# A change to a kernel

A Trainium2 kernel in raw Bass. Each change is traced through the code before it is run; then its result is given, and at the end why.

## The inputs

From the reference program:

~~~python
D_MODEL = 1024
BATCH = 1
SEQ = 512
DEPTH = 2
N_MEM = 256
N_MIXERS = 2
N_GLA = (DEPTH + 1) // 2
N_CONV = DEPTH // 2
GLA_HEADS = 4
GLA_DK = 128
GLA_DV = 256
GLA_QK = GLA_HEADS * GLA_DK
GLA_V = GLA_HEADS * GLA_DV
GLA_GATE_RANK = 16
GLA_GATE_NORM = 16.0
GLA_CHUNK = 64
CONV_CH = D_MODEL
CONV_WIDTH = 31
MEM_HEADS = 4
MEM_DH = 128
MEM_W = MEM_HEADS * MEM_DH
D_FF = 2816
ALPHA = (2 * DEPTH) ** 0.25
BETA = (8 * DEPTH) ** -0.25
LN_EPS = 1e-5
RMS_EPS = 1e-6
GLA_IN = 2 * GLA_QK + 2 * GLA_V + GLA_GATE_RANK + MEM_W
GLA_OUT_IN = GLA_V + MEM_W
CONV_IN = 2 * CONV_CH + MEM_W
CONV_OUT_IN = CONV_CH + MEM_W
kernel_name = "hybrid_gla_conformer_deepnorm_memory"
_drawn_inputs = setup_inputs
def setup_inputs(seed: int = 0) -> dict:
    key = jax.random.key(seed)
    ks = jax.random.split(key, 20)
    nrm = lambda k, shape, s: jax.random.normal(k, shape, jnp.float32) * s
    return {
        "x": nrm(ks[0], (BATCH, SEQ, D_MODEL), 1.0),
        "mem": nrm(ks[1], (BATCH, N_MEM, D_MODEL), 1.0),
        "ln_g": 1.0 + nrm(ks[2], (DEPTH, 3, D_MODEL), 0.01),
        "ln_b": nrm(ks[3], (DEPTH, 3, D_MODEL), 0.01),
        "ffn1_w_gu": nrm(ks[4], (DEPTH, D_MODEL, 2 * D_FF), D_MODEL ** -0.5),
        "ffn1_w_down": nrm(ks[5], (DEPTH, D_FF, D_MODEL), BETA * D_FF ** -0.5),
        "ffn2_w_gu": nrm(ks[6], (DEPTH, D_MODEL, 2 * D_FF), D_MODEL ** -0.5),
        "ffn2_w_down": nrm(ks[7], (DEPTH, D_FF, D_MODEL), BETA * D_FF ** -0.5),
        "mem_w_kv": nrm(ks[8], (DEPTH, D_MODEL, 2 * MEM_W), D_MODEL ** -0.5),
        "gla_w_in": nrm(ks[9], (N_GLA, D_MODEL, GLA_IN), D_MODEL ** -0.5),
        "gla_w_gate2": nrm(ks[10], (N_GLA, GLA_GATE_RANK, GLA_QK), GLA_GATE_RANK ** -0.5),
        "gla_b_gate": nrm(ks[11], (N_GLA, GLA_QK), 0.01),
        "gla_g_onorm": 1.0 + nrm(ks[12], (N_GLA, GLA_DV), 0.01),
        "gla_w_out": nrm(ks[13], (N_GLA, GLA_OUT_IN, D_MODEL), BETA * GLA_OUT_IN ** -0.5),
        "conv_w_in": nrm(ks[14], (N_CONV, D_MODEL, CONV_IN), D_MODEL ** -0.5),
        "conv_w_dw": nrm(ks[15], (N_CONV, CONV_WIDTH, CONV_CH), CONV_WIDTH ** -0.5),
        "conv_b_dw": nrm(ks[16], (N_CONV, CONV_CH), 0.01),
        "conv_ln_g": 1.0 + nrm(ks[17], (N_CONV, CONV_CH), 0.01),
        "conv_ln_b": nrm(ks[18], (N_CONV, CONV_CH), 0.01),
        "conv_w_out": nrm(ks[19], (N_CONV, CONV_OUT_IN, D_MODEL), BETA * CONV_OUT_IN ** -0.5),
    }
def setup_inputs(seed=0):
    import zlib
    import numpy as np
    out = dict(_drawn_inputs(seed))
    spreads = {}
    factors = {'gla_w_gate2': 3.108,
     'gla_b_gate': 24.252,
     'gla_g_onorm': 55.629,
     'conv_b_dw': 8.0,
     'conv_ln_g': 53.668,
     'conv_ln_b': 54.165,
     'mem': 3.328,
     'mem_w_kv': 3.24}
    for name, (base, spread) in spreads.items():
        noise = np.random.default_rng([zlib.crc32(name.encode()), seed]).standard_normal(out[name].shape)
        drawn = base * np.exp(spread * noise) if base else spread * noise
        out[name] = __import__('jax').numpy.asarray(drawn.astype(out[name].dtype))
    for name, factor in factors.items():
        out[name] = (out[name] * factor).astype(out[name].dtype)
    return out
~~~

## The kernel

This version passes the check below. Parts that the changes do not touch are left out, as marked.

~~~python
from contextlib import ExitStack
import concourse.bass as bass
from concourse import mybir
ALU = mybir.AluOpType
ACT = mybir.ActivationFunctionType
F32 = mybir.dt.float32
F32R = mybir.dt.float32r
I32 = mybir.dt.int32
AX_X = mybir.AxisListType.X
P = 128
SEQ = 512
D = 1024
DK = D // P
TB = SEQ // P
NMEM = 256
MB = NMEM // P
FF = 2816
FK = FF // P
# ... lines 19 to 23 left out
WIDTH = 31
PAD = WIDTH - 1
# ... lines 26 to 29 left out
GATE_NORM = 16.0
# ... lines 31 to 41 left out
N_FFN = FK + 16
FFN_N = [8, 70, 108, 168]
GLA_N, GLA_OUT_N = 46, 62
CONV_N, CONV_OUT_N = 146, 160
DIAG_N = CONV_N + 10
# ... lines 47 to 50 left out
TAPS_K = [8, 8, 8, 7]
# ... lines 52 to 70 left out
def tokens(ln, h):
    return slice(0, SEQ) if HALVED[ln] == DK else slice(HALF * h, HALF * h + HALF)
def blocks(ln, h):
    return range(TB) if HALVED[ln] == DK else range(2 * h, 2 * h + 2)
RES_BASE = [0, 8, 24, 32, 40, 40, 56]
# ... lines 76 to 81 stand in the diff
        def views(*specs):
            got = []
            with ExitStack() as part:
                for n, (name, shape, dt) in enumerate(specs):
                    got.append(part.enter_context(nc.sbuf_tensor(name, shape, dt)))
            return got
        def sb(name, shape, dt=F32):
            return ctx.enter_context(nc.sbuf_tensor(name, shape, dt))
        w_tap_hi = sb("w_tap_hi", [P, 2 * WIDTH], F32R)
        w_tap_lo = sb("w_tap_lo", [P, 2 * WIDTH], F32R)
        tiny = sb("tiny", [P, 72])
        prm = sb("prm", [P, ROWS])
        w_dw = sb("w_dw", [P, DK * WIDTH])
        ident = sb("ident", [P, P])
# ... lines 96 to 98 left out
        align = sb("align", [P, ALIGN])
        xhi = sb("xhi", [P, DK, SEQ], F32R)
        xlo = sb("xlo", [P, DK, SEQ], F32R)
        u = sb("u", [P, DK, SEQ])
# ... lines 103 to 108 stand in the diff
        act_out = [scratch[:, 7, :], scratch[:, 8, :]]
        diag_rstd = rstd
        mean_sq, sq_mean, var, rs = tiny[:, 0:8], tiny[:, 8:12], tiny[:, 12:16], tiny[:, 16:20]
        rms_v, rms_r, minus_half = tiny[:, 20:36], tiny[:, 36:52], tiny[:, 52:68]
        row_max, neg_max, row_sum, inv_sum = (small[:, 4 * i:4 * i + 4] for i in range(4))
        xin, mem_in, mem_hi, mem_lo, kv_t, kv_v, rows_in, dw_in = views(
# ... lines 115 to 117 left out
            ("rows_in", [ROWS, P], F32), ("dw_in", [WIDTH, D], F32))
        h_hi, h_lo = views(("h_hi", [P, FK, SEQ], F32R), ("h_lo", [P, FK, SEQ], F32R))
        qkv, mo_hi_g, mo_lo_g, qm_g, bk, ke, v_tok = views(
# ... lines 121 to 123 left out
        _, states, att0 = views(
            ("q_k", [P, 8, SEQ], F32), ("states", [P, 2, 7, 256], F32), ("att0", [P, TB, P], F32))
        _, r_act, _, y_lo, y_hi = views(
            ("q_k2", [P, 8, SEQ], F32), ("r_act", [P, 8, SEQ], F32), ("mo_qm", [P, 12, SEQ], F32),
            ("y_lo", [P, 8, SEQ], F32R), ("y_hi", [P, 8, SEQ], F32R))
        conv_in, _, qm_c, mo_hi_c, mo_lo_c, kv_c, pp_c, c_lo, cin_hi, cin_lo = views(
# ... lines 130 to 133 left out
        c_hi, = views(("c_hi", [P, DK, SEQ], F32R))
# ... lines 135 to 146 left out
        bank = [ctx.enter_context(nc.psum_tensor(f"bank{i}", [P, SEQ], F32)) for i in range(8)]
        def mean_at(ln):
            return bank[6][:, :] if HALVED[ln] == DK else bank[5][:, HALF:SEQ]
        rows_loaded, mem_loaded, x_loaded, consts, gate_w_loaded = (
            sem(n) for n in ("rows_loaded", "mem_loaded", "x_loaded", "consts", "gate_w_loaded"))
        raw_loaded = [sem("raw_loaded0"), sem("raw_loaded1")]
        hi_ready, lo_ready, w_used = sem("hi_ready"), sem("lo_ready"), sem("w_used")
        tr_done, tr_evac = sem("tr_done"), sem("tr_evac")
        mem_hi_ready, mem_ready = sem("mem_hi_ready"), sem("mem_ready")
        kv_evac, kvv_done, kvv_evac, kv_stored, kv_loaded = (
            sem(n) for n in ("kv_evac", "kvv_done", "kvv_evac", "kv_stored", "kv_loaded"))
        silu_done, mul_done, h_hi_done, h_done = (
            sem(n) for n in ("silu_done", "mul_done", "h_hi_done", "h_done"))
        y_even, y_evac, res_done, u0_ready, u_acc, q_acc, sq_done = (
            sem(n) for n in ("y_even", "y_evac", "res_done", "u0_ready", "u_acc", "q_acc", "sq_done"))
        shift_mm, shift_ready, stats_mm, stat_step, var_ready, rs_ready, rstd_diag, mean_mm, rstd_mm = (
            sem(n) for n in ("shift_mm", "shift_ready", "stats_mm", "stat_step", "var_ready",
                             "rs_ready", "rstd_diag", "mean_mm", "rstd_mm"))
        y_half, u_half, sq_half, q_half = (sem(n) for n in ("y_half", "u_half", "sq_half", "q_half"))
        centred, normed, affine_done, x_hi_ready, x_ready = (
            sem(n) for n in ("centred", "normed", "affine_done", "x_hi_ready", "x_ready"))
        gla_evac, z_mm, gate_act, gate_chain, vt_mm, v_evac, exps, prods = (
            sem(n) for n in ("gla_evac", "z_mm", "gate_act", "gate_chain", "vt_mm", "v_evac",
                             "exps", "prods"))
        scores_mm, max_done, neg_max_done, p_exp, inv_done, p_norm, pt_mm, pt_evac, mo_mm, mo_hi_done, mo_done = (
            sem(n) for n in ("scores_mm", "max_done", "neg_max_done", "p_exp", "inv_done", "p_norm",
                             "pt_mm", "pt_evac", "mo_mm", "mo_hi_done", "mo_done"))
        kdt_mm, kdt_evac, att_mm, att_evac, ds_mm, state_done, o_mm, o_read, ss_done = (
            sem(n) for n in ("kdt_mm", "kdt_evac", "att_mm", "att_evac", "ds_mm", "state_done",
                             "o_mm", "o_read", "ss_done"))
        reset_done, att_clear = sem("reset_done"), sem("att_clear")
# ... lines 178 to 183 stand in the diff
        fin_mm, fin_act, fin_dve, out_stored = (sem(n) for n in ("fin_mm", "fin_act", "fin_dve", "out_stored"))
        block = ctx.enter_context(nc.Block())
        @block.sync
        def _(sp):
            def load(n, s, src, free=None):
                if not isinstance(n, int) or n >= 2:
                    sp.wait_ge(lo_ready, n - 1 if free is None else free)
                sp.dma_start(raw[:, s, 0:src.shape[1], 0:src.shape[2]], src).then_inc(raw_loaded[s], 16)
            def cols(w, c0, width=256):
                return w[:, :, bass.ds(c0, width)]
            def ffn(f):
                layer, which = divmod(f, 2)
# ... lines 196 to 215 stand in the diff
                load(n0 + 5, 1, cols(wa, 768))
                load(n0 + 6, 0, cols(wb, 512))
                load(n0 + 7, 1, cols(wb, 768))
            def load_parameters():
                r0 = 0
                for name, rows in (("ln_g", DEPTH * 3 * DK), ("ln_b", DEPTH * 3 * DK), ("conv_b_dw", DK),
# ... lines 222 to 225 left out
                    sp.dma_start(rows_in[r0:r0 + rows, :], src).then_inc(rows_loaded, 16)
                    r0 += rows
                sp.dma_start(dw_in[:, :], a["conv_w_dw"][0]).then_inc(rows_loaded, 16)
            sp.dma_start(mem_in[:, :, :], a["mem"][0].rearrange("(b p) d -> p b d", p=P)).then_inc(mem_loaded, 16)
            for layer in range(DEPTH):
                w = a["mem_w_kv"][layer].rearrange("(k p) n -> p k n", p=P)
                for c in range(4):
                    n = KV_N + 4 * layer + c
                    load(n, n % 2, cols(w, c * 256))
                    if n == 1:
                        sp.dma_start(xin[:, :, :], a["x"][0].rearrange("(b p) d -> p b d", p=P)).then_inc(x_loaded, 16)
# ... lines 237 to 240 left out
            load(n, 0, cols(w, 3088))
            load(n + 1, 1, cols(w, 3344, P))
            load(n + 2, 0, cols(w, 3072, P))
            load(n + 3, 1, cols(w, 3472, P))
            sp.wait_ge(x_ready, x_base(LN_FFN[0]) + DK)
            sp.wait_ge(kv_stored, 64)
            sp.dma_start(kv_of[0], kv_dram[0]).then_inc(kv_loaded, 16)
            with sp.Fori(0, 6) as i:
                load(n + 4 + 2 * i, 0, cols(w, i * 512))
                load(n + 5 + 2 * i, 1, cols(w, i * 512 + 256))
# ... lines 251 to 255 left out
            with sp.Fori(0, 2) as i:
                load(n + 2 * i, 0, cols(w, i * 256))
                load(n + 2 * i + 1, 1, cols(w, i * 256 + D))
            load(n + 4, 0, cols(w, 2 * D))
            load(n + 5, 1, cols(w, 2 * D + 256))
            sp.wait_ge(x_ready, x_base(LN_FFN[2]) + DK)
            sp.dma_start(kv_of[1], kv_dram[1]).then_inc(kv_loaded, 16)
            load(n + 6, 0, cols(w, 768))
# ... lines 264 to 269 stand in the diff
            for k in range(DK):
                sp.wait_ge(fin_act, k + 1)
                sp.dma_start(to[:, 0:2, k * P:(k + 1) * P], out_tok[:, k, 0:2, :]).then_inc(out_stored, 16)
            for k in range(DK):
                if k < 4:
                    sp.wait_ge(fin_dve, k + 1)
                else:
                    sp.wait_ge(fin_act, DK + k - 3)
                sp.dma_start(to[:, 2:4, k * P:(k + 1) * P], out_tok[:, k, 2:4, :]).then_inc(out_stored, 16)
            sp.wait_ge(out_stored, 16 * 2 * DK)
        @block.gpsimd
        def _(pool):
            def split_lo(n, s, kc=8, width=256, after_dve=False):
                pool.wait_ge(hi_ready, n + 1)
                if after_dve:
                    pool.wait_ge(lo_ready, n)
                nc.gpsimd.tensor_tensor(wlo[:, s, 0:kc, 0:width], raw[:, s, 0:kc, 0:width],
                                        whi[:, s, 0:kc, 0:width].bitcast(F32), ALU.subtract).then_inc(lo_ready, 1)
# ... lines 288 to 305 left out
            nc.gpsimd.memset(ident[:, :], 0.0).then_inc(consts, 1)
            pool.wait_ge(consts, 2)
            nc.gpsimd.affine_select(out=ident[:, :], in_=ident[:, :], compare_op=ALU.not_equal, fill=1.0,
                                    base=0, pattern=[[-1, P]], channel_multiplier=1).then_inc(consts, 1)
            nc.gpsimd.memset(minus_half, -0.5).then_inc(consts, 1)
            for k in range(DK):
                pool.wait_ge(mem_hi_ready, 2 * k + 2)
                nc.gpsimd.tensor_tensor(mem_lo[:, k, :], kv_t[:, 0, k, :],
                                        mem_hi[:, k, :].bitcast(F32), ALU.subtract).then_inc(mem_ready, 1)
            lo_of(0, range(DK), slice(0, SEQ), xlo, xhi)
# ... lines 316 to 321 stand in the diff
            m = att_mask.rearrange("p (b i) -> p b i", b=TB)
            nc.gpsimd.affine_select(out=m, in_=m, compare_op=ALU.is_ge, fill=0.0, base=0,
                                    pattern=[[0, TB], [1, P]], channel_multiplier=-1).then_inc(gla_masks, 1)
            pool.wait_ge(gla_masks, 2)
            nc.gpsimd.memset(m[0:CHUNK, :, CHUNK:P], 0.0).then_inc(gla_masks, 1)
            split_lo(GLA_N + 2, 0, 8, P, after_dve=True)
            split_lo(GLA_N + 3, 1, 8, P)
            with pool.Fori(0, 5) as i:
# ... lines 330 to 335 left out
            with pool.Fori(0, 2) as q:
# ... lines 337 to 352 left out
        def _(act):
            def split_hi(turn, s, kc=8, width=256, late=False):
# ... lines 355 to 357 left out
                if not isinstance(n, int) or n >= 2:
                    act.wait_ge(w_used, n - 1)
                loads = turn + 1 if not isinstance(turn, int) or n < DIAG_N else turn - 1
# ... lines 361 to 363 left out
                nc.scalar.copy(whi[:, s, 0:kc, 0:width], raw[:, s, 0:kc, 0:width]).then_inc(hi_ready, 1)
            def ffn_pair(f, i, nxt):
                t0 = FFN_N[f] // 2
                act.wait_ge(w_used, FFN_N[f] + 2 * i + 1)
                split_hi(t0 + i + 1, 0, 8 if nxt else DOWN_K[0], late=f == 3)
                for t in range(2):
                    if not isinstance(i, int) or f + i > 0:
                        act.wait_ge(h_done, FK * f + 2 * i)
                    nc.scalar.activation(act_out[t], bank[t][:, :], ACT.Silu).then_inc(silu_done, 1)
                act.wait_ge(w_used, FFN_N[f] + 2 * i + 2)
# ... lines 374 to 376 left out
                for t in range(2):
                    act.wait_ge(mul_done, FK * f + 2 * i + t + 1)
# ... lines 379 to 398 left out
            def shift_copy(ln, b=4):
                act.wait_ge(shift_mm, ln + 1)
                nc.scalar.activation(shift, bank[b][:, :], ACT.Copy, scale=1.0 / P).then_inc(shift_ready, 1)
            def down_pair(f, p):
                t0 = (FFN_N[f] + FK) // 2 + 2 * p
# ... lines 404 to 424 left out
            def affine(ln, h, ks, hi, g_row, b_row, func=ACT.Identity):
# ... lines 426 to 429 left out
                for k in ks:
                    act.wait_ge(normed, done + k + 1)
                    nc.scalar.activation(u[:, k, tok], u[:, k, tok], func, scale=prm[:, g_row + k:g_row + k + 1],
                                         bias=prm[:, b_row + k:b_row + k + 1]).then_inc(affine_done, 1)
                    if k > ks[0] and hi is not None:
                        rounded(k - 1)
                if hi is not None:
# ... lines 437 to 448 left out
            def ffn(f):
                ffn_pair(f, 0, True)
                with act.Fori(1, FK // 2 - 1) as i:
                    ffn_pair(f, i, True)
                ffn_pair(f, FK // 2 - 1, False)
                for p in range(4):
                    down_pair(f, p)
                if f < 3:
                    norm(LN_FFN[f], (FFN_N[f] + FK) // 2 + 8, P if f == 0 else 256)
            def exps_of(m, h):
# ... lines 459 to 463 left out
                for b in range(TB):
                    nc.scalar.activation(probs[:, b, :], bank[4 + b // 2][:, (b % 2) * 256:(b % 2) * 256 + 256],
                                         ACT.Exp, scale=MEM_SCALE, bias=neg_max[:, b:b + 1],
# ... lines 467 to 494 left out
            for n in range(8):
                act.wait_ge(w_used, n + 1)
# ... lines 497 to 503 left out
                if n == 2:
# ... lines 505 to 507 left out
                    nc.scalar.copy(w_dw[:, :], bank[5][:, 0:DK * WIDTH]).then_inc(tr_evac, 1)
                    act.wait_ge(tr_evac, DK + 2)
                    nc.scalar.copy(w_tap_hi[:, :], w_dw[:, PE_C * WIDTH:DK * WIDTH]).then_inc(tap_split, 1)
# ... lines 511 to 522 left out
            def step(j, kc=8, width=256):
                act.wait_ge(w_used, GLA_N + j + 1)
                split_hi(t0 + (j + 2) // 2, j % 2, kc, width)
            def gate(h):
# ... lines 527 to 531 left out
                nc.scalar.activation(exp_a, exp_a, ACT.Exp, scale=-1.0).then_inc(gate_act, 1)
                act.wait_ge(gate_act, 3 * h + 2)
                nc.scalar.activation(exp_a, exp_a, ACT.Ln, bias=1.0).then_inc(gate_act, 1)
            def decays(h):
# ... lines 536 to 539 left out
                nc.scalar.activation(exp_a, b_h, ACT.Exp, scale=1.0 / GATE_NORM).then_inc(exps, 1)
                nc.scalar.activation(exp_b, b_h, ACT.Exp, scale=-1.0 / GATE_NORM).then_inc(exps, 1)
                nc.scalar.activation(exp_last[:, h, :], bk[:, h, CHUNK - 1:SEQ:CHUNK], ACT.Exp,
                                     scale=1.0 / GATE_NORM).then_inc(exps, 1)
                act.wait_ge(prods, 4 * h + 2)
                nc.scalar.activation(exp_a, gate_t, ACT.Exp, scale=1.0 / GATE_NORM).then_inc(exps, 1)
# ... lines 546 to 559 left out
            for j in range(8):
                if j < 6:
                    step(4 + j)
                else:
                    act.wait_ge(w_used, GLA_N + 4 + j + 1)
# ... lines 565 to 607 left out
            out_proj(LN_GLA_OUT, GLA_OUT_N)
            ffn(1)
            ffn(2)
            t0 = CONV_N // 2
# ... lines 612 to 624 stand in the diff
            def sigmoids(i):
                if i:
                    act.wait_ge(glu_done, 2 * i)
                for t in range(2):
# ... lines 629 to 642 left out
            conv_step(7)
            sigmoids(2)
            mo_hi_copy(1, 0)
            exps_of(1, 1)
# ... lines 647 to 666 stand in the diff
            probs_back(1, 3)
            split_hi(CONV_OUT_N // 2, 1, A_K)
            for t in range(2):
                c = PE_C + t
# ... lines 671 to 696 left out
        def _(dve):
            def split_lo(n, s, kc=8, width=256):
                dve.wait_ge(hi_ready, n + 1)
                if not isinstance(n, int) or n:
                    dve.wait_ge(lo_ready, n)
                nc.vector.tensor_tensor(wlo[:, s, 0:kc, 0:width], raw[:, s, 0:kc, 0:width],
                                        whi[:, s, 0:kc, 0:width].bitcast(F32), ALU.subtract).then_inc(lo_ready, 1)
            def ffn_pair(f, i, nxt=True):
                split_lo(FFN_N[f] + 2 * i + 2, 0, 8 if nxt else DOWN_K[0])
                for t in range(2):
                    dve.wait_ge(w_used, FFN_N[f] + 2 * i + 2)
                    dve.wait_ge(silu_done, FK * f + 2 * i + t + 1)
                    nc.vector.tensor_tensor(act_out[t], act_out[t], bank[2 + t][:, :], ALU.mult).then_inc(mul_done, 1)
                split_lo(FFN_N[f] + 2 * i + 3, 1, 8 if nxt else DOWN_K[1])
                for t in range(2):
                    dve.wait_ge(h_hi_done, FK * f + 2 * i + t + 1)
# ... lines 713 to 736 left out
            def scaled_x(ln, d):
                res = RES_BASE[ln] + RES_PER[ln] * d
                src = u if RES_PER[ln] == 1 else xlo[:, :, :].bitcast(F32)
                if d == 0:
                    nc.vector.tensor_scalar(u[:, 0, :], src[:, 0, :], ALPHA, None, ALU.mult).then_inc(res_done, 1)
                else:
                    nc.vector.scalar_tensor_tensor(out=u[:, d, :], in0=src[:, d, :], scalar=ALPHA, in1=shift,
                                                   op0=ALU.mult, op1=ALU.subtract).then_inc(res_done, 1)
                if RES_PER[ln] == 2:
                    dve.wait_ge(res_done, res + 1)
                    nc.vector.scalar_tensor_tensor(out=u[:, d, :], in0=xhi[:, d, :].bitcast(F32), scalar=ALPHA,
                                                   in1=u[:, d, :], op0=ALU.mult, op1=ALU.add).then_inc(res_done, 1)
            def residual_pair(ln, p, n_used, coef, banks):
                for t in range(2):
# ... lines 751 to 757 left out
                    else:
                        dve.wait_ge(w_used, n_used)
                    nc.vector.scalar_tensor_tensor(out=u[:, d, :], in0=bank[banks[t]][:, :], scalar=coef, in1=u[:, d, :],
                                                   op0=ALU.mult, op1=ALU.add).then_inc(y_evac, 1)
# ... lines 762 to 766 left out
            def half_block(ln, h, d, n_used, coef, banks):
                tok, no = tokens(ln, h), half_no(ln, h, d)
                dve.wait_ge(res_done, RES_BASE[ln] + RES_PER[ln] * (d + 1))
                if h == 1 and d == 7:
                    dve.wait_ge(w_used, n_used)
                else:
                    dve.wait_ge(y_even, EVEN_BASE[ln] + 3 + 2 * h + d - 6 + 1)
                nc.vector.scalar_tensor_tensor(out=u[:, d, tok], in0=bank[banks[h][d % 2]][:, tok], scalar=coef,
                                               in1=u[:, d, tok], op0=ALU.mult, op1=ALU.add).then_inc(y_half, 1)
# ... lines 776 to 789 left out
            def norm_by_halves(ln, n_used, coef, banks, n, width=256):
# ... lines 791 to 797 left out
                half_block(ln, 1, 6, None, coef, banks)
                if n is not None:
                    split_lo(n, 0)
                half_block(ln, 1, 7, n_used, coef, banks)
                half_square(ln, 1, 6)
# ... lines 803 to 808 stand in the diff
                    if p < 3:
                        split_lo(n0 + 4 * p + 4, 0, DOWN_K[0])
                        residual_pair(ln, p, n0 + 4 * p + 4, 0.5, DOWN_BANKS[p])
                        split_lo(n0 + 4 * p + 5, 1, DOWN_K[1])
                norm_by_halves(ln, n0 + 16, 0.5, DOWN_BANKS[3], n0 + 16 if f < 3 else None, P if f == 0 else 256)
# ... lines 814 to 819 left out
            def diagonal(to, values, b):
                return nc.vector.tensor_scalar(to[:, b * P:(b + 1) * P], ident[:, :], values[:, b:b + 1], None, ALU.mult)
            def diagonals(to, values, done, bs=range(TB)):
                for b in bs:
                    last = diagonal(to, values, b)
                last.then_inc(done, 1)
            def norm(ln, h, n=None, width=256):
# ... lines 827 to 829 left out
                nc.vector.tensor_scalar(mean_sq[:, c0:c0 + 2 * nb], bank[5][:, c0:c0 + 2 * nb], 1.0 / D, None,
                                        ALU.mult).then_inc(stat_step, 1)
                dve.wait_ge(stat_step, 3 * unit + 1)
                nc.vector.tensor_tensor(sq_mean[:, part], mean_sq[:, c0:c0 + nb], mean_sq[:, c0:c0 + nb],
                                        ALU.mult).then_inc(stat_step, 1)
# ... lines 835 to 839 left out
                def centre(k):
                    nc.vector.scalar_tensor_tensor(out=u[:, k, tok], in0=mean_at(ln), scalar=-1.0 / D, in1=u[:, k, tok],
                                                   op0=ALU.mult, op1=ALU.add).then_inc(centred, 1)
                def scale(k):
                    dve.wait_ge(centred, DK * unit + k + 1)
                    nc.vector.tensor_tensor(u[:, k, tok], u[:, k, tok], bank[7][:, tok], ALU.mult).then_inc(normed, 1)
# ... lines 846 to 849 left out
                diagonals(diag_rstd, rs, rstd_diag, bs)
                if n is not None:
# ... lines 852 to 855 left out
                for k in range(DK):
                    scale(k)
            def ffn(f):
                ffn_pair(f, 0)
                with dve.Fori(1, FK // 2 - 1) as i:
                    ffn_pair(f, i)
                ffn_pair(f, FK // 2 - 1, False)
                residual_ffn(f, LN_FFN[f], FFN_N[f] + FK)
            def maxima(m, h):
# ... lines 865 to 871 left out
                nc.vector.tensor_scalar(neg_max, row_max, -MEM_SCALE, None, ALU.mult).then_inc(neg_max_done, 1)
            def normalise(m, h):
# ... lines 874 to 878 left out
                for b in range(TB):
                    nc.vector.tensor_scalar(probs[:, b, :], probs[:, b, :], inv_sum[:, b:b + 1], None,
                                            ALU.mult).then_inc(p_norm, 1)
# ... lines 882 to 888 left out
            def mo_lo_part(m, h):
# ... lines 890 to 899 left out
            def gate(h):
# ... lines 901 to 906 left out
                nc.vector.tensor_tensor_scan(bk[:, h, :], reset, gate_t, 0.0, ALU.mult, ALU.add).then_inc(gate_chain, 1)
            def decayed(h):
# ... lines 909 to 914 left out
                nc.vector.tensor_tensor(gate_t.rearrange("p (c s) -> p c s", s=CHUNK),
                                        b_h[:, :, CHUNK - 1:CHUNK].to_broadcast([P, NCH, CHUNK]), b_h,
                                        ALU.subtract).then_inc(prods, 1)
                dve.wait_ge(exps, 4 * h + 1)
                nc.vector.scalar_tensor_tensor(out=qkv[:, h, :], in0=qkv[:, h, :], scalar=GLA_SCALE, in1=exp_a,
                                               op0=ALU.mult, op1=ALU.mult).then_inc(prods, 1)
                dve.wait_ge(exps, 4 * h + 2)
                nc.vector.tensor_tensor(ke[:, h, :], qkv[:, 4 + h, :], exp_b, ALU.mult).then_inc(prods, 1)
                dve.wait_ge(exps, 4 * h + 4)
                nc.vector.tensor_tensor(qkv[:, 4 + h, :], qkv[:, 4 + h, :], exp_a, ALU.mult).then_inc(prods, 1)
# ... lines 925 to 927 left out
            for h in range(HEADS):
                maxima(0, h)
# ... lines 930 to 941 left out
                mo_lo_part(0, h)
# ... lines 943 to 954 left out
            for h in range(HEADS):
                s_h = states[:, h % 2, :, :]
                for c in range(7):
# ... lines 958 to 963 left out
                    else:
                        dve.wait_ge(state_done, 7 * h + c)
                        nc.vector.scalar_tensor_tensor(out=s_h[:, c, :], in0=s_h[:, c - 1, :],
                                                       scalar=exp_last[:, h, c:c + 1], in1=add,
                                                       op0=ALU.mult, op1=ALU.add).then_inc(state_done, 1)
# ... lines 969 to 973 left out
            nc.vector.tensor_scalar(rms_v, bank[4][:, 0:16], 1.0 / 256, RMS_EPS, ALU.mult, ALU.add).then_inc(rms_var, 1)
            dve.wait_ge(rms_rs, 1)
            for h in range(HEADS):
                diagonals(ke[:, h, :], rms_r[:, TB * h:TB * h + TB], rms_diag)
            for h in range(HEADS):
                dve.wait_ge(rms_bcast, h + 1)
                for k in (2 * h, 2 * h + 1):
                    g = ROW_ONORM + k % 2
                    nc.vector.scalar_tensor_tensor(out=u[:, k, :], in0=u[:, k, :], scalar=prm[:, g:g + 1],
                                                   in1=bank[4 + h][:, :], op0=ALU.mult, op1=ALU.mult).then_inc(y_scaled, 1)
                for k in (2 * h, 2 * h + 1):
                    dve.wait_ge(y_scaled, k + 1)
                    dve.wait_ge(gla_evac, 21 + k + 1)
                    nc.vector.tensor_tensor(u[:, k, :], u[:, k, :], r_act[:, k, :], ALU.mult).then_inc(y_ready, 1)
# ... lines 988 to 995 left out
            def glu(i, c_evac):
                dve.wait_ge(conv_evac, c_evac)
                for t in range(2):
                    nc.vector.tensor_tensor(conv_in[:, 2 * i + t, PAD:PAD + SEQ], conv_in[:, 2 * i + t, PAD:PAD + SEQ],
                                            act_out[t], ALU.mult).then_inc(glu_done, 1)
            def cin_lo_parts():
                for t in range(2):
# ... lines 1003 to 1020 stand in the diff
                    for t in range(2):
                        c = 2 * i + t
                        src = conv_in[:, c, j:j + SEQ]
                        w = w_dw[:, c * WIDTH + j:c * WIDTH + j + 1]
                        if j == 0:
                            nc.vector.tensor_scalar(u[:, c, :], src, w, prm[:, ROW_BDW + c:ROW_BDW + c + 1],
                                                    ALU.mult, ALU.add).then_inc(taps_done, 1)
                        else:
                            dve.wait_ge(taps_done, 2 * WIDTH * i + 2 * (j - 1) + t + 1)
                            nc.vector.scalar_tensor_tensor(out=u[:, c, :], in0=src, scalar=w, in1=u[:, c, :],
                                                           op0=ALU.mult, op1=ALU.add).then_inc(taps_done, 1)
                    for step, *which in between.get(j, ()):
                        step(*which)
# ... lines 1034 to 1041 left out
            def add_squares(i):
# ... lines 1043 to 1049 left out
            split_lo(n0 + 3, 1)
            glu(0, 4)
            taps(0, {7: [(split_lo, n0 + 4, 0)], 14: [(split_lo, n0 + 5, 1), (glu, 1, 8)], 20: [(split_lo, n0 + 6, 0)],
                     25: [(maxima, 1, 0)], 27: [(split_lo, n0 + 7, 1)], 28: [(normalise, 1, 0)]})
            dve.wait_ge(taps_done, 2 * WIDTH)
# ... lines 1055 to 1066 stand in the diff
            take_out_shift(2)
            dve.wait_ge(conv_evac, 22)
            take_out_shift(3)
            add_squares(2)
            split_lo(CONV_OUT_N + 2, 0)
            add_squares(3)
# ... lines 1073 to 1082 left out
        def _(pe):
            def mm3(to, s, k, t, hi, lo, start, stop):
                w = slice(t * P, t * P + P)
                nc.tensor.matmul(to, whi[:, s, k, w], hi, start=start, stop=False)
                nc.tensor.matmul(to, whi[:, s, k, w], lo, start=False, stop=False)
                return nc.tensor.matmul(to, wlo[:, s, k, w], hi, start=False, stop=stop)
            def mm3_half(h, to, s, k, t, hi, lo, k_in, start, stop):
                w, tok = slice(t * P, t * P + P), slice(HALF * h, HALF * h + HALF)
                nc.tensor.matmul(to[:, tok], whi[:, s, k, w], hi[:, k_in, tok], start=start, stop=False, skip_group_check=True)
                nc.tensor.matmul(to[:, tok], whi[:, s, k, w], lo[:, k_in, tok], start=False, stop=False, skip_group_check=True)
                return nc.tensor.matmul(to[:, tok], wlo[:, s, k, w], hi[:, k_in, tok], start=False, stop=stop,
                                        skip_group_check=True)
            def chunk(n, s, banks, ready=None):
                pe.wait_ge(lo_ready, n + 1)
                if ready is not None:
                    last = by_halves(s, banks, xhi, xlo, ready, True)
                else:
                    for k in range(DK):
                        for t, b in enumerate(banks):
                            last = mm3(bank[b][:, :], s, k, t, xhi[:, k, :], xlo[:, k, :], k == 0, k == DK - 1)
                last.then_inc(w_used, 1)
            def by_halves(s, banks, hi, lo, ready, start):
                for k in range(DK + 1):
                    if k < DK:
                        pe.wait_ge(x_hi_ready, ready + k + 1)
                        for t, b in enumerate(banks):
                            for half in (whi, wlo):
                                nc.tensor.matmul(bank[b][:, :], half[:, s, k, t * P:t * P + P], hi[:, k, 0:SEQ],
                                                 start=(start and k == 0 and half is whi), stop=False)
                    if k:
                        pe.wait_ge(x_ready, ready + k)
                        for t, b in enumerate(banks):
                            last = nc.tensor.matmul(bank[b][:, :], whi[:, s, k - 1, t * P:t * P + P], lo[:, k - 1, :],
# ... lines 1116 to 1119 left out
            def sums(ln, h):
# ... lines 1121 to 1127 left out
                for j, x in enumerate((usum, qsum)):
# ... lines 1129 to 1143 left out
            def fed_half(ln, h, s, banks):
                tok, base = tokens(ln, h), x_base(ln, h)
                for k in range(DK + 1):
                    if k < DK:
                        pe.wait_ge(x_hi_ready, base + k + 1)
                        for t, b in enumerate(banks):
                            for half in (whi, wlo):
                                nc.tensor.matmul(bank[b][:, tok], half[:, s, k, t * P:t * P + P], xhi[:, k, tok],
                                                 start=(h == 0 and k == 0 and half is whi), stop=False, skip_group_check=True)
                    if k:
                        pe.wait_ge(x_ready, base + k)
                        for t, b in enumerate(banks):
                            last = nc.tensor.matmul(bank[b][:, tok], whi[:, s, k - 1, t * P:t * P + P], xlo[:, k - 1, tok],
# ... lines 1157 to 1160 left out
            def first_chunks(ln, n, banks0, banks1):
                for h in range(2):
                    pe.wait_ge(lo_ready, n + 1)
                    last = fed_half(ln, h, 0, banks0)
                    if h:
                        last.then_inc(w_used, 1)
                    else:
                        spread_rstd(ln, 1)
                        pe.wait_ge(lo_ready, n + 2)
                        pe.wait_ge(y_half, half_no(ln, 1, 7) + 1)
                    for k in range(DK):
                        for t, b in enumerate(banks1):
                            last = mm3_half(h, bank[b], 1, k, t, xhi, xlo, k, h == 0 and k == 0, k == DK - 1)
                    if h:
                        last.then_inc(w_used, 1)
            def ffn_pair(f, i, between=None):
                n = FFN_N[f] + 2 * i
                if not isinstance(i, int):
                    pe.wait_ge(silu_done, FK * f + 2 * i)
# ... lines 1180 to 1183 left out
                if between is not None:
                    between()
                if not isinstance(i, int):
                    pe.wait_ge(mul_done, FK * f + 2 * i)
                chunk(n + 1, 1, (2, 3))
            def down_pair(f, p):
                ln, n = LN_FFN[f], FFN_N[f] + FK + 4 * p
                k0 = 0
                for c, kc in enumerate(DOWN_K):
                    pe.wait_ge(lo_ready, n + c + 1)
                    if p == 0:
                        pe.wait_ge(h_done, FK * f + k0 + kc)
                    if c == 0 and p == 1:
                        pe.wait_ge(silu_done, FK * (f + 1))
                    elif c == 0 and p == 2:
                        pe.wait_ge(mul_done, FK * (f + 1))
                    for t in range(2):
                        for k in range(k0, k0 + kc):
                            last = mm3(bank[DOWN_BANKS[p][t]][:, :], c % 2, k - k0, t, h_hi[:, k, :], h_lo[:, k, :],
                                       k == 0, k == FK - 1)
                        if t == 1:
                            last.then_inc(w_used, 1)
                        elif c == len(DOWN_K) - 1:
                            last.then_inc(y_even, 1)
                    k0 += kc
            def down_halves(f):
                ln, n = LN_FFN[f], FFN_N[f] + FK + 12
                def part(h, c):
                    k0 = sum(DOWN_K[:c])
                    pe.wait_ge(lo_ready, n + c + 1)
                    if c == 0:
                        pe.wait_ge(y_evac, Y_BASE[ln] + (6 if h else 4))
                    for t in range(2):
# ... lines 1217 to 1220 left out
                        if h == 1 and t == 1:
                            last.then_inc(w_used, 1)
# ... lines 1223 to 1247 left out
            def out_a(ln, n0, p, m, mo_hi, mo_lo):
                n, b0 = n0 + 4 * (p // 2) + p % 2, 2 * (p % 2)
                pe.wait_ge(lo_ready, n + 1)
# ... lines 1251 to 1256 left out
                last.then_inc(w_used, 1)
            def out_b(ln, n0, p, y_h, y_l, base):
                n, b0 = n0 + 4 * (p // 2) + 2 + p % 2, 2 * (p % 2)
                pe.wait_ge(lo_ready, n + 1)
                if p == 0 and base is not None:
                    by_halves(0, (0, 1), y_h, y_l, base, False).then_inc(w_used, 1)
                    return
                for t in range(2):
# ... lines 1265 to 1268 left out
                    last.then_inc(w_used if t else y_even, 1)
            def out_halves(ln, n0, m, mo_hi, mo_lo, y_h, y_l):
                out_a(ln, n0, 2, m, mo_hi, mo_lo)
                pe.wait_ge(lo_ready, n0 + 6)
# ... lines 1273 to 1277 left out
                last.then_inc(w_used, 1)
                out_b(ln, n0, 2, y_h, y_l, None)
                pe.wait_ge(lo_ready, n0 + 8)
                for h in range(2):
                    for t in range(2):
                        for k in range(B_K):
                            last = mm3_half(h, bank[OUT_BANKS[3][h][t]], 1, k, t, y_h, y_l, k, False, k == B_K - 1)
                        last.then_inc(w_used if h and t else y_even, 1)
# ... lines 1286 to 1338 left out
            def parameters():
                pe.wait_ge(rows_loaded, 16 * 8)
                pe.wait_ge(tr_evac, 5)
                nc.tensor.transpose(bank[4][:, 0:ROWS], rows_in[:, :], ident[0:ROWS, 0:ROWS]).then_inc(tr_done, 1)
# ... lines 1343 to 1347 left out
            for n in range(8):
                pe.wait_ge(lo_ready, n + 1)
# ... lines 1350 to 1356 left out
                last.then_inc(w_used, 1)
# ... lines 1358 to 1361 left out
            def kv_values():
                pe.wait_ge(kv_evac, 16)
                pe.wait_ge(tr_evac, 10)
                for layer in range(DEPTH):
                    for j in range(MB):
                        for h in range(HEADS):
                            last = nc.tensor.transpose(bank[4 + 2 * layer + j][:, h * P:(h + 1) * P],
                                                       kv_t[:, layer, 4 + h, j * P:(j + 1) * P], ident[:, :])
# ... lines 1370 to 1411 left out
            for e in range(8):
# ... lines 1413 to 1419 left out
                for b in range(TB):
                    last = nc.tensor.transpose(bank[V_BANK[e]][:, b * P:(b + 1) * P], qkv[:, 8 + e, b * P:(b + 1) * P], ident[:, :])
                last.then_inc(vt_mm, 1)
            def keys_and_att(h):
# ... lines 1424 to 1426 left out
                for b in range(TB):
                    last = nc.tensor.transpose(bank[4][:, b * P:(b + 1) * P], qkv[:, 4 + h, b * P:(b + 1) * P], ident[:, :])
# ... lines 1429 to 1446 left out
            for h in range(HEADS):
# ... lines 1448 to 1453 left out
                for e in range(2):
                    to = bank[2 * (h % 2) + e]
                    if h >= 2:
                        pe.wait_ge(o_read, 4 * (h - 2) + 2 * e + 2)
                    cols = slice(h * 256 + e * P, h * 256 + (e + 1) * P)
                    for b in range(TB):
                        nc.tensor.matmul(to[:, b * P:(b + 1) * P], v_tok[:, b, cols], att[h % 2][:, b, :],
                                         start=(b == 0), stop=False, skip_group_check=True)
                    for c in range(1, NCH):
# ... lines 1463 to 1465 left out
                        last = nc.tensor.matmul(to[:, tok], states[:, h % 2, c - 1, e * P:(e + 1) * P], qkv[:, h, tok],
# ... lines 1467 to 1490 left out
                if p == 0:
                    shift_sum(LN_GLA_OUT)
            out_halves(LN_GLA_OUT, GLA_OUT_N, 0, mo_hi_g, mo_lo_g, y_hi, y_lo)
            ffn(1)
# ... lines 1495 to 1502 stand in the diff
                for j in range(TAPS_K[g]):
                    tap = 8 * g + j
                    for t in range(2):
                        last = mm3(bank[2 + t][:, :], g % 2, j, t, cin_hi[:, t, tap:tap + SEQ], cin_lo[:, t, tap:tap + SEQ],
                                   tap == 0, tap == WIDTH - 1)
                last.then_inc(w_used, 1)
            def conv_chunk(j, read=None):
                if read is not None:
# ... lines 1511 to 1555 left out
            def to_tokens(h, ks):
                for k in ks:
# ... lines 1558 to 1564 left out
                    for b in (2 * h, 2 * h + 1):
                        last = nc.tensor.transpose(bank[FIN_BANK[k % 4]][:, b * P:(b + 1) * P], u[:, k, b * P:(b + 1) * P], ident[:, :])
# ... lines 1567 to 1575 left out
def kernel(**inputs):
# ... lines 1577 to 1582 left out
    for name in _INS:
        x = _np.ascontiguousarray(inputs[name])
        arrays[f"in_{name}_dram"] = x
        aps[name] = nc.dram_tensor(f"in_{name}_dram", x.shape, _mybir.dt.from_np(x.dtype), kind="ExternalInput").ap()
    out = nc.dram_tensor("out_0_dram", (1, SEQ, D), _mybir.dt.float32, kind="ExternalOutput").ap()
# ... lines 1588 to 1590 left out
~~~

## The check

Each version is built for the chip and then run in the instruction-level simulator with its race detector on. The run must end, and the outputs must be finite and agree with the reference within bounds. A version can fail by a data race, a semaphore race, a deadlock, NaN or inf, wrong values, a read of memory that it has not written, or a refusal by the build. The simulator fills memory that was never written with NaN and refuses most reads of bytes that still belong to an earlier tile.

## Change 1, to the kernel above

~~~diff
--- before.py
+++ after.py
@@ -76,6 +76,7 @@
 RES_PER = {0: 1, 1: 2, 2: 1, 3: 1, 5: 2, 6: 1}
 def build(nc, a, out):
     kv_dram = nc.dram_tensor("kv_scratch", (DEPTH, P, 2048), F32, kind="Internal").ap()
+    diag_dram = nc.dram_tensor("diag_scratch", (len(TAPS_K), 2, P, 8, 2 * P), F32, kind="Internal").ap()
     with ExitStack() as ctx:
         def sem(name):
             return ctx.enter_context(nc.semaphore(name))
@@ -103,6 +104,7 @@
         raw = sb("raw", [P, 2, 8, 256])
         whi = sb("whi", [P, 2, 8, 256], F32R)
         wlo = sb("wlo", [P, 2, 8, 256], F32R)
+        diag_tmp, = views(("diag_tmp", [P, 8, 2 * P], F32R))
         scratch = sb("scratch", [P, 9, SEQ])
         usum, qsum, shift, delta, rstd = (scratch[:, i, :] for i in range(5))
         sq = [scratch[:, 5, :], scratch[:, 6, :]]
@@ -178,6 +180,7 @@
         rms_mm, rms_var, rms_rs, rms_diag, rms_bcast, y_scaled, y_ready, y_hi_done, y_done, gla_masks = (
             sem(n) for n in ("rms_mm", "rms_var", "rms_rs", "rms_diag", "rms_bcast", "y_scaled",
                              "y_ready", "y_hi_done", "y_done", "gla_masks"))
+        diag_built, diag_stored, diag_loaded = sem("diag_built"), sem("diag_stored"), sem("diag_loaded")
         conv_evac, glu_done, taps_done, conv_pad, tap_split, cin_hi_done, cin_done = (
             sem(n) for n in ("conv_evac", "glu_done", "taps_done", "conv_pad", "tap_split",
                              "cin_hi_done", "cin_done"))
@@ -196,20 +199,36 @@
                 w_gu = a["ffn1_w_gu" if which == 0 else "ffn2_w_gu"][layer].rearrange("(k p) n -> p k n", p=P)
                 w_dn = a["ffn1_w_down" if which == 0 else "ffn2_w_down"][layer].rearrange("(k p) n -> p k n", p=P)
                 n0 = FFN_N[f]
-                with sp.Fori(0, FK // 2) as i:
-                    load(n0 + 2 * i, 0, cols(w_gu, i * 256))
-                    load(n0 + 2 * i + 1, 1, cols(w_gu, i * 256 + FF))
+                if f == 0:
+                    for i in range(FK // 2):
+                        load(n0 + 2 * i, 0, cols(w_gu, i * 256))
+                        load(n0 + 2 * i + 1, 1, cols(w_gu, i * 256 + FF))
+                        if i < 2 * len(TAPS_K):
+                            sp.wait_ge(diag_built, i + 1)
+                            sp.dma_start(diag_dram[i // 2, i % 2], diag_tmp[:, :, :].bitcast(F32)).then_inc(diag_stored, 16)
+                else:
+                    with sp.Fori(0, FK // 2) as i:
+                        load(n0 + 2 * i, 0, cols(w_gu, i * 256))
+                        load(n0 + 2 * i + 1, 1, cols(w_gu, i * 256 + FF))
                 n0 += FK
                 with sp.Fori(0, 4) as p:
                     k = 0
                     for c, kc in enumerate(DOWN_K):
                         load(n0 + 4 * p + c, c % 2, cols(w_dn[:, k:k + kc, :], p * 256))
                         k += kc
+            def diagonals(g):
+                kc = TAPS_K[g]
+                sp.wait_ge(w_used, DIAG_N + g - 1)
+                for half, to in enumerate((whi, wlo)):
+                    sp.dma_start(to[:, g % 2, 0:kc, :].bitcast(F32), diag_dram[g, half, :, 0:kc, :]).then_inc(diag_loaded, 16)
             def out_proj(w, n0, free=None):
                 w = w.rearrange("(k p) n -> p k n", p=P)
                 wa, wb = w[:, B_K:B_K + A_K, :], w[:, 0:B_K, :]
                 load(n0, 0, cols(wa, 0), free)
                 load(n0 + 1, 1, cols(wa, 256), free)
+                if free is not None:
+                    diagonals(2)
+                    diagonals(3)
                 load(n0 + 2, 0, cols(wb, 0))
                 load(n0 + 3, 1, cols(wb, 256))
                 load(n0 + 4, 0, cols(wa, 512))
@@ -264,6 +283,9 @@
             load(n + 7, 1, cols(w, 768 + D))
             load(n + 8, 0, cols(w, 512))
             load(n + 9, 1, cols(w, 512 + D))
+            sp.wait_ge(diag_stored, 16 * 2 * len(TAPS_K))
+            diagonals(0)
+            diagonals(1)
             out_proj(a["conv_w_out"][0], CONV_OUT_N, free=DIAG_N)
             ffn(3)
             to = out[0].rearrange("(b p) d -> p b d", p=P)
@@ -316,6 +338,18 @@
             pool.wait_ge(tap_split, 1)
             nc.gpsimd.tensor_tensor(w_tap_lo[:, :], w_dw[:, PE_C * WIDTH:DK * WIDTH], w_tap_hi[:, :].bitcast(F32),
                                     ALU.subtract).then_inc(tap_split, 1)
+            pool.wait_ge(tap_split, 2)
+            for i in range(2 * len(TAPS_K)):
+                g, kc = i // 2, TAPS_K[i // 2]
+                if i:
+                    pool.wait_ge(diag_stored, 16 * i)
+                values = (w_tap_lo if i % 2 else w_tap_hi)[:, :].bitcast(F32).rearrange("p (t j) -> p j t", t=2)
+                for t in range(2):
+                    last = nc.gpsimd.tensor_tensor(
+                        diag_tmp[:, 0:kc, t * P:(t + 1) * P],
+                        ident[:, :].rearrange("p (a c) -> p a c", a=1).to_broadcast([P, kc, P]),
+                        values[:, 8 * g:8 * g + kc, t:t + 1].to_broadcast([P, kc, P]), ALU.mult)
+                last.then_inc(diag_built, 1)
             norm(LN_FFN[0])
             nc.gpsimd.memset(att_mask, 1.0).then_inc(gla_masks, 1)
             pool.wait_ge(gla_masks, 1)
@@ -612,13 +646,6 @@
             def conv_step(j, kc=8):
                 act.wait_ge(w_used, CONV_N + j + 1)
                 split_hi(t0 + (j + 2) // 2, j % 2, kc)
-            def diag_hi(g):
-                act.wait_ge(w_used, DIAG_N + g - 1)
-                for j in range(TAPS_K[g]):
-                    for t in range(2):
-                        w = w_tap_hi[:, t * WIDTH + 8 * g + j:t * WIDTH + 8 * g + j + 1].bitcast(F32)
-                        last = nc.scalar.activation(whi[:, g % 2, j, t * P:(t + 1) * P], ident[:, :], ACT.Copy, scale=w)
-                last.then_inc(hi_ready, 1)
             def a_copies(i):
                 for t in range(2):
                     nc.scalar.copy(conv_in[:, 2 * i + t, PAD:PAD + SEQ], bank[t][:, :]).then_inc(conv_evac, 1)
@@ -647,20 +674,17 @@
             for t in range(2):
                 act.wait_ge(glu_done, 4 + t + 1)
                 nc.scalar.copy(cin_hi[:, t, :], conv_in[:, PE_C + t, :]).then_inc(cin_hi_done, 1)
-            diag_hi(0)
+            act.sem_inc(hi_ready, len(TAPS_K))
             a_copies(2)
             probs_back(1, 1)
             act.wait_ge(w_used, DIAG_N)
             sigmoids(3)
             shift_copy(LN_CONV, 0)
-            diag_hi(1)
             mo_hi_copy(1, 1)
             exps_of(1, 2)
-            diag_hi(2)
             probs_back(1, 2)
             squares(LN_CONV, 0)
             mo_hi_copy(1, 2)
-            diag_hi(3)
             exps_of(1, 3)
             squares(LN_CONV, 1)
             split_hi(CONV_OUT_N // 2, 0, A_K)
@@ -803,6 +827,8 @@
                 half_square(ln, 1, 7)
                 norm(ln, 1, None if n is None else n + 1, width)
             def residual_ffn(f, ln, n0):
+                if f == 0:
+                    dve.wait_ge(diag_stored, 16 * 2 * len(TAPS_K))
                 for p in range(4):
                     split_lo(n0 + 4 * p + 2, 0, DOWN_K[2])
                     split_lo(n0 + 4 * p + 3, 1, DOWN_K[3])
@@ -1003,18 +1029,8 @@
                     dve.wait_ge(cin_hi_done, t + 1)
                     nc.vector.tensor_tensor(cin_lo[:, t, :], conv_in[:, PE_C + t, :], cin_hi[:, t, :].bitcast(F32),
                                             ALU.subtract).then_inc(cin_done, 1)
-            def diag_lo(g):
-                kc = TAPS_K[g]
-                dve.wait_ge(w_used, DIAG_N + g - 1)
-                if g == 0:
-                    dve.wait_ge(tap_split, 2)
-                values = w_tap_lo[:, :].bitcast(F32).rearrange("p (t j) -> p j t", t=2)[:, 8 * g:8 * g + kc, :]
-                for t in range(2):
-                    last = nc.vector.tensor_tensor(
-                        wlo[:, g % 2, 0:kc, t * P:(t + 1) * P],
-                        ident[:, :].rearrange("p (a c) -> p a c", a=1).to_broadcast([P, kc, P]),
-                        values[:, :, t:t + 1].to_broadcast([P, kc, P]), ALU.mult)
-                last.then_inc(lo_ready, 1)
+            def after_diagonals():
+                dve.sem_inc(lo_ready, len(TAPS_K))
             def taps(i, between):
                 dve.wait_ge(glu_done, (2, 4, 8)[i])
                 for j in range(WIDTH):
@@ -1055,12 +1071,12 @@
             dve.sem_inc(y_evac, 1)
             taps(1, {5: [(split_lo, n0 + 8, 0)],
                      14: [(maxima, 1, 1), (mo_lo_part, 1, 0), (split_lo, n0 + 9, 1), (glu, 3, 16), (normalise, 1, 1)],
-                     17: [(cin_lo_parts,), (diag_lo, 0)], 25: [(diag_lo, 1)], 27: [(mo_lo_part, 1, 1), (maxima, 1, 2)],
+                     17: [(cin_lo_parts,), (after_diagonals,)], 27: [(mo_lo_part, 1, 1), (maxima, 1, 2)],
                      30: [(normalise, 1, 2), (glu, 2, 20)]})
             dve.wait_ge(taps_done, 4 * WIDTH)
             take_out_shift(0)
             take_out_shift(1)
-            taps(2, {1: [(diag_lo, 2)], 4: [(diag_lo, 3)], 6: [(mo_lo_part, 1, 2), (maxima, 1, 3)], 8: [(add_squares, 0)],
+            taps(2, {6: [(mo_lo_part, 1, 2), (maxima, 1, 3)], 8: [(add_squares, 0)],
                      10: [(normalise, 1, 3)], 16: [(add_squares, 1)], 19: [(split_lo, CONV_OUT_N, 0, A_K)],
                      25: [(split_lo, CONV_OUT_N + 1, 1, A_K), (mo_lo_part, 1, 3)]})
             dve.wait_ge(taps_done, 6 * WIDTH)
@@ -1495,8 +1511,7 @@
             ffn(2)
             n0 = CONV_N
             def diag_chunk(g):
-                pe.wait_ge(hi_ready, DIAG_N + g + 1)
-                pe.wait_ge(lo_ready, DIAG_N + g + 1)
+                pe.wait_ge(diag_loaded, 32 * (g + 1))
                 if g == 0:
                     pe.wait_ge(cin_done, 2)
                     pe.wait_ge(conv_evac, 20)
~~~

### Trace

1. Hunks in order.
- `diag_dram` [4,2,P,8,256] F32, internal DRAM.
- `diag_tmp` [P,8,256] F32R by `views`, just before `scratch`.
- Semaphores `diag_built`, `diag_stored`, `diag_loaded`.
- SP: ffn(0) unrolled to 11 trips with eight stores; `diagonals(g)` loads whi/wlo slot g%2, called for 0 and 1 before `out_proj` and for 2 and 3 inside it.
- Pool: builds eight half-diagonals into `diag_tmp`.
- ACT: `diag_hi` removed; `sem_inc(hi_ready, 4)`.
- DVE: wait for `diag_stored` 128 in residual_ffn(0); `diag_lo` removed; `sem_inc(lo_ready, 4)` in `taps(1)`, step 17.
- PE: `diag_chunk` waits on `diag_loaded` instead of hi/lo.

2. Space and overlay. `views` closes its stack, so the following `scratch` starts on the same bytes. `diag_tmp` has 8*256*4 = 8192 bytes per partition, which is `scratch` rows 0..3 at 2048 bytes each: usum, qsum, shift, delta. `act_out` is rows 7 and 8, `sq` rows 5 and 6, `rstd` row 4; none is covered. No SBUF is added.

3. Do rows 0..3 get written while `diag_tmp` is live? ffn(0) pairs print only `act_out` there. The shift and sums belong to the residual, and DVE opens residual_ffn(0) with `dve.wait_ge(diag_stored, 16 * 2 * len(TAPS_K))`. ACT's `shift_copy` waits for `shift_mm`, whose PE source is left out; a shift from the first residual block would follow that DVE wait. Pool's `norm` follows the builds in program order. No conflict shows in the printed lines.

4. Pool's operands. `w_tap_hi` is covered by tap_split 1 and `w_tap_lo` by tap_split 2. `ident` was finished by Pool before PE's transposes, which ACT's tap copy follows through `tr_evac`. Shapes are [P,kc,128] on all three operands, all SBUF. Multiplying by 1 or 0 leaves already rounded values unchanged. The form is that of the removed DVE instruction.

5. Build/store handshake. Trip i=0: Pool writes with no wait, diag_built=1; SP stores, diag_stored=16. i=1: Pool waits 16, writes, diag_built=2; SP stores the low half. i=7: Pool waits 112, writes kc=7 rows; SP stores the full 8 rows, row 7 holding g=2's bytes, written at i=5. No unwritten byte is stored, and no two stores are in flight together, so `diag_stored` is unambiguous.

6. Could SP stall there? After loads 8 and 9 SP waits for diag_built 1. Pool needs the parameters and the x split, both before ffn(0). The eight stores fit in 11 trips, so DVE's 128 arrives. This closes.

7. `act.sem_inc(hi_ready, 4)`. Could it pass DVE's wait for chunk 155 early, since a sequencer increment does not wait for engine completion? conv_step(7) writes chunk n = 2*(73+4)+1 = 155. Before the increment ACT waits for glu_done 6, from `glu(3, 16)`, which DVE issues after `split_lo(n0+9, 1)` has waited for hi_ready 156. So the count is already 156 and goes to 160.

8. `dve.sem_inc(lo_ready, 4)`. It follows `cin_lo_parts`, which waits for cin_hi_done 2, behind glu_done 6, behind split_lo 155 on DVE's strict FIFO. The count goes 156 to 160. `split_lo(160)` then wants hi_ready 161 and lo_ready 160, and both match.

9. Slot reuse. diagonals(0) waits for w_used 155: chunk 154, the last reader of slot 0, is done. diagonals(1) waits for 156: chunk 155, slot 1. diagonals(2) waits for 157, which is diagonal chunk 0; diagonals(3) for 158. No write meets an old reader. Weights 160 and 161 reach whi only after ACT's split_hi wait on w_used n-1 = 159 and 160.

10. Progress at the end of SP. Loads 160 and 161 go out with free=156, then diagonals 2 and 3, then load 162, which waits for lo_ready 161. split_lo(160) needs w_used 159, hence diagonal chunk 2, already loaded. No cycle.

11. DRAM read after write. SP waits for diag_stored 128 before diagonals(0), so all eight stores have landed. The DMA sides are both F32 views, so no cast is requested. Whether the builder objects to F32R matmul operands filled by such a DMA is not stated; no refusal is inferred.

12. `diag_loaded`. Each `diagonals(g)` issues two DMAs of +16 on this one semaphore. PE waits for `32 * (g + 1)`. Can the 32 for g=0 come from anything but the two loads of g=0? SP issues diagonals(0) at w_used 155 and diagonals(1) at w_used 156. Nothing on SP waits for `diag_loaded` between them. PE reaches w_used 156 with chunk 155, independent of diagonals(0) landing, and only then runs diag_chunk(0). So four DMAs, with 64 increments in all, can be in flight at PE's wait for 32. Engine increments of g=1's loads can fill part of the 32 while `wlo[:, 0]` is still arriving.

13. Does queue order close it? The Trainium skill's page on DMA says that completion is not FIFO per issuing engine, and that two DMAs in flight sharing a semaphore can satisfy a wait with each other's engine increments. It asks for one semaphore per in-flight slot. The kernel's `raw_loaded[s]` is split by slot; `diag_loaded` is not.

14. Later trips repeat it. diagonals(2) starts at w_used 157, while diagonals(1) may be in flight, so the wait for 64 can be met by loads of g=2. diagonals(3) starts at 158 beside diagonals(2). Only the last wait, 128, needs every increment.

15. Other shared counters: `rows_loaded`, `kv_stored` and `out_stored` are waited on only at totals where printed; `kv_loaded`'s second DMA follows a whole layer. They do not have this shape.

16. Weighing. Memory reuse, counts and progress close. The remaining fault is the wait for 32 on a semaphore that two unordered pairs of DMAs raise. It is an ambiguity of the program's ordering on every schedule, though the wrong data itself depends on timing. The data race on `whi`/`wlo` is its consequence. The forecast is a semaphore race at diag_chunk(0)'s wait; a pass would need the detector to accept one queue's DMAs as completing in order.

Verdict before the run: it fails with a semaphore race (chance of passing: 20 in 100).

### Result

The version failed with a data race.

~~~text
PsumBankConflict: PSUM bank conflict (core 0): Activation READ(bank0) and the earlier PE WRITE(bank0) both use PSUM bank 0, partitions 0-31, and nothing orders them: the earlier instruction is PE instruction #7780 and engine Activation is only synchronized with PE instructions through #7735.
Prior Instruction I-10941 :  PE Matmult out=[dt.float32@bank0_set:[[512, 128], [1, 512]]] in=[dt.float32r@xhi_set+3584:[[4096, 128], [1, 512]], dt.float32r@wlo_set+1792:[[4096, 128], [1, 128]]] start_tensor_calc=False stop_tensor_calc=True tile_size=(128, 128) tile_position=(0, 0) 
Current Instruction I-2246 : ACT TensorCopy out=[dt.float32@conv_in_set+2198:[[4336, 128], [1, 512]]] in=[dt.float32@bank0_set:[[512, 128], [1, 512]]]  update:S[conv_evac]++1
~~~

## Trying a fix

The message pairs ACT's copy of bank 0 into `conv_in`, the t=0 copy of `a_copies(2)`, with PE #7780, whose operands `xhi_set+3584` and `wlo_set+1792` are k=7 of slot 0, t=0: the last matmul into bank 0 of, likely, chunk 154. ACT is ordered only through #7735. The removed `diag_hi(0)` opened with `act.wait_ge(w_used, DIAG_N + g - 1)`, that is 155, and so also guarded this copy; its replacement `sem_inc` waits for nothing. The repair supplies that wait at the same place. The other removed ACT waits: 156 still stands before `sigmoids(3)`, and 157 and 158 precede no printed bank read that relied on them. The unordered DMA pairs of steps 12 to 14 also remain, so `diag_loaded` is split by slot, as `raw_loaded` is.

~~~diff
--- before.py
+++ after.py
@@ -181,5 +181,6 @@
             sem(n) for n in ("rms_mm", "rms_var", "rms_rs", "rms_diag", "rms_bcast", "y_scaled",
                              "y_ready", "y_hi_done", "y_done", "gla_masks"))
-        diag_built, diag_stored, diag_loaded = sem("diag_built"), sem("diag_stored"), sem("diag_loaded")
+        diag_built, diag_stored = sem("diag_built"), sem("diag_stored")
+        diag_loaded = [sem("diag_loaded0"), sem("diag_loaded1")]
         conv_evac, glu_done, taps_done, conv_pad, tap_split, cin_hi_done, cin_done = (
             sem(n) for n in ("conv_evac", "glu_done", "taps_done", "conv_pad", "tap_split",
@@ -221,5 +222,5 @@
                 sp.wait_ge(w_used, DIAG_N + g - 1)
                 for half, to in enumerate((whi, wlo)):
-                    sp.dma_start(to[:, g % 2, 0:kc, :].bitcast(F32), diag_dram[g, half, :, 0:kc, :]).then_inc(diag_loaded, 16)
+                    sp.dma_start(to[:, g % 2, 0:kc, :].bitcast(F32), diag_dram[g, half, :, 0:kc, :]).then_inc(diag_loaded[g % 2], 16)
             def out_proj(w, n0, free=None):
                 w = w.rearrange("(k p) n -> p k n", p=P)
@@ -676,4 +677,5 @@
                 nc.scalar.copy(cin_hi[:, t, :], conv_in[:, PE_C + t, :]).then_inc(cin_hi_done, 1)
             act.sem_inc(hi_ready, len(TAPS_K))
+            act.wait_ge(w_used, DIAG_N - 1)
             a_copies(2)
             probs_back(1, 1)
@@ -1512,5 +1514,5 @@
             n0 = CONV_N
             def diag_chunk(g):
-                pe.wait_ge(diag_loaded, 32 * (g + 1))
+                pe.wait_ge(diag_loaded[g % 2], 32 * (g // 2 + 1))
                 if g == 0:
                     pe.wait_ge(cin_done, 2)
~~~

Count 155 on `w_used` is reached when chunk 154 ends, so the bank 0 and bank 1 copies follow its last matmuls; the old code waited at the same point, so no new cycle arises. Per slot the PE waits are 32, 32, 64, 64, and SP issues g+2 only after chunk g has raised `w_used`, so no foreign increment can fill a wait. One semaphore is added. The main risk is a left-out bank read that relied on another removed wait. Chance of passing: 80 in 100.

The patched version passed the check.

The pass confirms the restored `act.wait_ge(w_used, DIAG_N - 1)`, which cures the bank fault and keeps the change whole. The split of `diag_loaded` is not proven, as no run tested it alone. That no bank read relied on counts 157 and 158 rests on left-out lines, among them those that open `exps_of`. The wait could also stand just before the `sem_inc`. The patched version was not run on a chip.

## Why change 1 failed

The deciding rule is in the message, and the Trainium skill's PSUM page agrees: a TensorE write and a ScalarE access to one bank and quadrant at once raise `PSUM_COLLISION`, and colliding reads return wrong data. Before the change, the wait inside `diag_hi(0)` alone, among the printed ACT lines, put `a_copies(2)` after conv chunk 154; `conv_step(7)` reaches only w_used 154, that is chunk 153, and the `glu_done` waits bring no word from PE about chunk 154.

On a chip. It would be harmed too if the two overlap, or if the copy takes an unfinished sum; no run shows it.

The trace in hindsight. Step 1 noted "`diag_hi` removed" and no later step listed the waits that left with it. Step 7 took up the replacement `act.sem_inc(hi_ready, 4)` but asked only whether it came too early for DVE, not what its ACT neighbour, `a_copies(2)`, needed. The printed `a_copies` reads `bank[t]`, and `conv_step` stops at w_used 154; these two lines show the gap.

Step 16 is therefore false where it says that memory reuse closes, since nothing orders the read of bank 0 after chunk 154, and where it calls the semaphore "the remaining fault". Steps 12 to 14 describe a real hazard by the DMA page: one `diag_loaded` for two DMA pairs in flight. The failing run reported only the bank conflict, so it does not show how the checker would judge that wait. The patched version does not have it: each `diag_loaded[g % 2]` serves one pair at a time, because `diagonals(2)` waits for w_used 157, after diagonal chunk 0 has met its 32.

To carry over. When a helper that waits on a semaphore is deleted or reduced to an increment, list its waits and check which later reads and writes, on the same engine or behind its signals, were ordered only by them.
